# A change to a kernel

A Trainium2 kernel in Tile. Each change is traced through the code before it is run; then its result is given, and at the end why.

## The inputs

From the reference program:

~~~python
D_MODEL = 1024
BATCH = 1
SEQ = 256
DEPTH = 2
N_A_LAYERS = DEPTH // 2
N_B_LAYERS = DEPTH - N_A_LAYERS
RMS_EPS = 1e-6
RET_HEADS = D_MODEL // 256
RET_QK_DIM = D_MODEL // RET_HEADS
RET_V_DIM = 2 * D_MODEL // RET_HEADS
RET_IN_WIDTH = 6 * D_MODEL
RET_CHUNK = 128
RET_ROT_BASE = 10000.0
GN_EPS = 1e-6
ATT_HEADS = 16
ATT_HEAD_DIM = D_MODEL // ATT_HEADS
DIL_GROUPS = ((128, 1), (512, 4), (2048, 16))
N_GROUPS = 3
ATT_BLOCK = 128
ROPE_THETA = 500000.0
ROPE_DIMS = ATT_HEAD_DIM // 4
Q_WIDTH = N_GROUPS * ATT_HEADS * ATT_HEAD_DIM
D_FF = 2816
CONV_WIDTH = 3
MEM_LEN = 256
EPS = 1e-6
GLA_HEADS = 4
GLA_DV = 96
GLA_DK = 48
GLA_QK = GLA_HEADS * GLA_DK
GLA_WIDTH = GLA_HEADS * GLA_DV
GLA_GATE_RANK = 16
GLA_TAU = 16.0
GLA_CHUNK = 64
CONV_WIDTH_2 = 256
CONV_K = 3
MLA_HEADS = 6
MLA_NOPE = 64
MLA_ROPE = 32
MLA_V = 64
MLA_Q_RANK = 256
MLA_KV_RANK = 256
MLA_WIDTH = MLA_HEADS * MLA_V
ROPE_BASE = 10000.0
Q_BLOCK = 128
D_MIX = GLA_WIDTH + CONV_WIDTH_2 + MLA_WIDTH
def setup_inputs(seed=0):
    out = dict(first_inputs(seed))
    for name, value in second_inputs(seed + 1).items():
        if name != "x":
            out[name + "_2"] = value
    return out
def setup_inputs(seed=0):
    import zlib
    import numpy as np
    out = dict(_drawn_inputs(seed))
    spreads = {}
    factors = {'kv_norm': 3.264,
     'norm_ffn_post': 2.89,
     'ffn_conv_b': 2.833,
     'norm_mix_2': 4.492,
     'gla_b_gate_2': 44.078,
     'gla_norm_2': 64.0,
     'mla_q_norm_2': 8.0,
     'mla_kv_norm_2': 8.0,
     'norm_xattn_2': 29.041,
     'norm_mem_2': 27.652,
     'norm_final_2': 7.945}
    for name, (base, spread) in spreads.items():
        noise = np.random.default_rng([zlib.crc32(name.encode()), seed]).standard_normal(out[name].shape)
        drawn = base * np.exp(spread * noise) if base else spread * noise
        out[name] = __import__('jax').numpy.asarray(drawn.astype(out[name].dtype))
    for name, factor in factors.items():
        out[name] = (out[name] * factor).astype(out[name].dtype)
    return out
~~~

## The kernel

This version passes the check below. Parts that the changes do not touch are left out, as marked.

~~~python
from contextlib import ExitStack
import numpy as np
import concourse.bass as bass
import concourse.tile as tile
from concourse import mybir
from concourse._compat import with_exitstack
F32 = mybir.dt.float32
F32R = mybir.dt.float32r
BF16 = mybir.dt.bfloat16
I32 = mybir.dt.int32
AF = mybir.ActivationFunctionType
ALU = mybir.AluOpType
PSUM = bass.MemoryType.PSUM
T = 256
D = 1024
DFF = 2816
NFF = DFF // 128
EPS = 1e-6
NEG = -1.0e30
LNEXP = "natural_log_exp_and_others"
GAINS = {}
_off = 0
# ... lines 23 to 31 left out
NGAIN = _off
def _bc(ap, shape):
    return ap.to_broadcast(shape)
@with_exitstack
def tile_hybrid_decoder(ctx: ExitStack, tc: tile.TileContext, I, out, stages=None):
    nc = tc.nc
    act, dve, pool, pe = nc.scalar, nc.vector, nc.gpsimd, nc.tensor
    cst = ctx.enter_context(tc.tile_pool(name="cst", bufs=1))
    wraw = ctx.enter_context(tc.tile_pool(name="wraw", bufs=3))
    wsp = ctx.enter_context(tc.tile_pool(name="wsp", bufs=5))
    wk = ctx.enter_context(tc.tile_pool(name="wk", bufs=5))
    sm = ctx.enter_context(tc.tile_pool(name="sm", bufs=8))
    acc = ctx.enter_context(tc.tile_pool(name="acc", bufs=4, space=PSUM))
    def stage_pool(stack, name, bufs=1, **kw):
        return stack.enter_context(tc.tile_pool(name=name, bufs=bufs, reuse_waits="tile", **kw))
    class Banks:
        def __init__(self, pl, tags):
            self.pl, self.tags = pl, tags
        def tile(self, shape, dt, tag, name):
            tg, n = self.tags[tag]
            return self.pl.tile(shape, dt, tag=tg, name=name, bufs=n)
    x = [cst.tile([128, D], F32, name=f"x{t}") for t in range(2)]
    ident = cst.tile([128, 128], F32, name="ident")
    gains = cst.tile([128, NGAIN], F32, name="gains")
    nc.sync.dma_start(out=ident, in_=I["c_ident"])
    for t in range(2):
        nc.sync.dma_start(out=x[t], in_=I["x"][t * 128:(t + 1) * 128, :])
    act.dma_start(out=gains, in_=I["gains"])
    mhalf = cst.tile([128, 8], F32, name="mhalf")
    pool.memset(mhalf, -0.5)
    ones = cst.tile([128, 1], F32, name="ones")
    pool.memset(ones, 1.0)
    def gain(name, j):
        o, w = GAINS[name]
        return gains[:, o + j:o + j + 1]
    def wload(pieces, nk, nc_cols, g=None, g0=0):
        raw = wraw.tile([128, 2048], F32, tag="raw", name="raw")
# ... lines 69 to 76 left out
        for k0 in range(0, nk, per):
            n = min(per, nk - k0)
            h = wsp.tile([128, 1024], F32R, tag="h", name="wh")
            l = wsp.tile([128, 1024], F32R, tag="l", name="wl")
# ... lines 81 to 97 left out
    def mm3(ps, xh, xl, wh, wl, first, last, a_form):
        for i, (u, w) in enumerate(((xh, wh), (xl, wh), (xh, wl))):
            lt, r = (u, w) if a_form else (w, u)
            pe.matmul(ps, lhsT=lt, rhs=r, start=first and i == 0, stop=last and i == 2)
    def proj_a(xT, pieces, nk, ncols, g=None, g0=0, split=512, skew=False, finish=None, par=False):
        xh, xl = xT
        ng = ncols // split
        ps = [[acc.tile([128, 512], F32, tag="acc", name="pa") for _ in range(ng)] for _ in range(2)]
        kstep = min(nk, 2048 // ncols) if ncols in (256, 576, 768) else 4
        loaded = []
        for k0 in range(0, nk, kstep):
            n = min(kstep, nk - k0)
            w = wload([p[k0 * 128:(k0 + n) * 128, :] for p in pieces], n, ncols, g, g0 + k0)
            loaded.append((k0, n, w))
        if skew:
            order = [(t, li, k) for t in range(2) for li in range(len(loaded)) for k in range(loaded[li][1])]
        else:
            order = [(t, li, k) for li in range(len(loaded)) for k in range(loaded[li][1]) for t in range(2)]
        for t, li, k in order:
            k0, n, (hs, ls) = loaded[li]
            kk = k0 + k
            ts = slice(t, T, 2) if par else slice(t * 128, (t + 1) * 128)
            for c in range(ng):
                cs = slice(c * split, (c + 1) * split)
                mm3(ps[t][c][:, :split], xh[:, kk, ts], xl[:, kk, ts], hs[k][:, cs], ls[k][:, cs],
                    kk == 0, kk == nk - 1, True)
            if finish and kk == nk - 1:
                finish(t, ps[t])
        return ps
    def proj_b(xT, pieces, nk, ncols, g=None, g0=0):
        xh, xl = xT
        nj = ncols // 128
        ps = [acc.tile([128, 2, 256], F32, tag="acc", name="pb") for _ in range((nj + 1) // 2)]
# ... lines 131 to 139 left out
    def proj_out(zT, src, nk, g, finish):
        zh, zl = zT
        ps = [[acc.tile([128, 512], F32, tag="acc", name="po") for _ in range(2)] for _ in range(2)]
        def mms(t, k0, n, w):
            for c in range(2):
                hs, ls = w[c]
                for k in range(n):
                    kk = k0 + k
                    ts = slice(t * 128, (t + 1) * 128)
                    mm3(ps[t][c], zh[:, kk, ts], zl[:, kk, ts], hs[k], ls[k], kk == 0, kk == nk - 1, True)
        for k0 in range(0, nk, 4):
            w = [wload([src[k0 * 128:(k0 + 4) * 128, c * 512:(c + 1) * 512]], 4, 512, g, k0) for c in range(2)]
            if k0 + 4 < nk:
                for c in range(2):
                    hs, ls = w[c]
                    for k in range(4):
                        kk = k0 + k
                        for t in range(2):
                            ts = slice(t * 128, (t + 1) * 128)
                            mm3(ps[t][c], zh[:, kk, ts], zl[:, kk, ts], hs[k], ls[k], kk == 0, False, True)
            else:
                for t in range(2):
                    mms(t, k0, 4, w)
                    finish(t, ps[t])
    def rstd(ss, n):
        r = sm.tile([128, 8], F32, tag="rs", name="rs")
        pool.tensor_scalar(r[:, :n], ss, EPS, None, ALU.add)
        pool.tensor_tensor(out=r[:, :n], in0=r[:, :n], in1=mhalf[:, :n], op=ALU.pow)
        return r[:, :n]
    def split(hdst, ldst, src):
        act.copy(out=hdst, in_=src)
        dve.tensor_tensor(out=ldst, in0=src, in1=hdst.bitcast(F32), op=ALU.subtract)
    def stats(src):
        scr = wk.tile([128, D], BF16, tag="w", name="sq")
        ss = sm.tile([128, 1], F32, tag="ss", name="ss")
        act.activation(out=scr, in_=src, func=AF.Square, scale=1.0 / 32.0, accum_out=ss)
        return rstd(ss, 1)
    def transpose_in(src, t, pspool, tag, dst):
        dh, dl = dst
        ts = slice(t * 128, (t + 1) * 128)
        for j in range(2):
            ps = pspool.tile([128, 4, 128], F32, tag=tag, name="pt")
            for k in range(4):
                kk = 4 * j + k
                pe.transpose(ps[:, k, :], src[:, kk * 128:(kk + 1) * 128], ident)
            split(dh[:, 4 * j:4 * j + 4, ts], dl[:, 4 * j:4 * j + 4, ts], ps)
    def new_xT(name="xT"):
        return (cst.tile([128, 8, T], F32R, tag=name + "h", name=name + "h"),
                cst.tile([128, 8, T], F32R, tag=name + "l", name=name + "l"))
    def rows(rs, pspool, tag, dst):
        ps = pspool.tile([128, 512], F32, tag=tag, name="prow")
        for t in range(2):
            pe.matmul(ps[:, t * 128:(t + 1) * 128], lhsT=_bc(rs[t], [128, 128]), rhs=ident, start=True, stop=True)
        dve.tensor_copy(out=dst, in_=ps[:, :T])
        return dst
    def post_norm(t, ps, gpost):
        ss = sm.tile([128, 2], F32, tag="ss2", name="ss2")
        r = sm.tile([128, 1], F32, tag="ss", name="pr")
        ds = []
        for c in range(2):
            cs = slice(c * 512, (c + 1) * 512)
            scr = wk.tile([128, 512], BF16, tag="scr", name="scr", bufs=1)
            act.activation(out=scr, in_=ps[c], func=AF.Square, scale=1.0 / 32.0, accum_out=ss[:, c:c + 1])
            d = wk.tile([128, 512], F32, tag="w", name="dx")
# ... lines 204 to 214 left out
    def plain_add(t, ps):
        for c in range(2):
            cs = slice(c * 512, (c + 1) * 512)
            dve.tensor_tensor(out=x[t][:, cs], in0=x[t][:, cs], in1=ps[c], op=ALU.add)
    def load_row(pl, name, j):
        g = pl.tile([128, D], F32, name="grow")
        pool.dma_start(out=g, in_=I[name][j:j + 1, :].partition_broadcast(128)
                       if I[name].shape[0] > 1 else I[name].partition_broadcast(128))
        return g
    def silu_of(dst, src):
        log_sigmoid(dst, src)
        act.activation(out=dst, in_=dst, func=AF.Exp)
        dve.tensor_tensor(out=dst, in0=dst, in1=src, op=ALU.mult)
    def log_sigmoid(dst, src):
        act.activation(out=dst, in_=src, func=AF.Abs)
        act.activation(out=dst, in_=dst, func=AF.Exp, scale=-1.0)
        act.activation(out=dst, in_=dst, func=AF.Ln, bias=1.0)
        dve.scalar_tensor_tensor(out=dst, in0=src, scalar=0.0, in1=dst, op0=ALU.min, op1=ALU.subtract)
    def retention(before_out=None, after=()):
        st = ExitStack()
        zp = stage_pool(st, "rz", side="right")
        inner = ExitStack()
        p1 = stage_pool(inner, "r1")
        p2 = stage_pool(inner, "r2", bufs=2)
        ps = stage_pool(inner, "rps", bufs=4, space=PSUM)
        gpost = load_row(zp, "norm_mix_post", 0)
        cs = p1.tile([128, 2, T], F32, name="cs")
        nc.sync.dma_start(out=cs, in_=I["c_retcs"])
        dec = p1.tile([128, 4, 384], F32, name="dec")
        nc.sync.dma_start(out=dec, in_=I["c_dec"])
        zh = zp.tile([128, 16, T], F32R, name="zh")
        zl = zp.tile([128, 16, T], F32R, name="zl")
        xT = new_xT()
        rs = []
        for t in range(2):
            transpose_in(x[t], t, ps, "wk", xT)
            rs.append(stats(x[t]))
        rbc = rows(rs, ps, "wk", p1.tile([128, T], F32, name="rbc"))
        csr = p1.tile([128, 2, T], F32, name="csr")
        for i in range(2):
            dve.tensor_tensor(out=csr[:, i, :], in0=cs[:, i, :], in1=rbc, op=ALU.mult)
        win = I["ret_w_in"]
        dst = {}
        for h in range(4):
            if h % 2 == 0:
                for nm, base in (("q", 0), ("k", 1024)):
                    bk = proj_b(xT, [win[:, base + h * 256:base + h * 256 + 512]], 8, 512, "ret")
                    o = p1.tile([128, 4, T], F32, tag="qk" + nm, name="qk" + nm)
                    for i in range(2):
                        a = wk.tile([128, 2, T], F32, tag="w", name="ra")
                        b = wk.tile([128, 2, T], F32, tag="w", name="rb")
# ... lines 266 to 271 left out
                for i in range(2):
                    sp = ps.tile([128, 512], F32, tag="wk", name="sp")
# ... lines 274 to 280 left out
                    s = p2.tile([128, 384], F32, tag="st", name="st", bufs=3)
# ... lines 282 to 285 left out
            v = p2.tile([128, 2, 512], F32, tag="v", name="v")
            for t in range(2):
                act.activation(out=v[:, t, :], in_=va[t][0], func=AF.Copy, scale=rs[t])
            yn = p2.tile([128, 2, 512], F32, tag="yn", name="yn")
            for t in range(2):
                y = ps.tile([128, 512], F32, tag="wk", name="y")
# ... lines 292 to 296 left out
                bs = sm.tile([128, 6], F32, tag="bs", name="bs")
                mv = sm.tile([128, 2], F32, tag="mv", name="mv")
# ... lines 299 to 303 left out
            sg = p2.tile([128, 4, T], F32, tag="sg", name="sg")
# ... lines 305 to 308 left out
            for t in range(2):
                ts = slice(t * 128, (t + 1) * 128)
                yt = ps.tile([128, 4, 128], F32, tag="wk", name="yt")
                for f in range(4):
                    pe.transpose(yt[:, f, :], yn[:, t, f * 128:(f + 1) * 128], ident)
                z = wk.tile([128, 4, 128], F32, tag="w", name="z")
# ... lines 315 to 319 left out
        if use:
            use(after)
        st.close()
    def ffn(l):
        st = ExitStack()
        p1 = stage_pool(st, "f1")
        p2 = stage_pool(st, "f2", bufs=4)
        ps = stage_pool(st, "fps", bufs=4, space=PSUM)
        gpost = load_row(p1, "norm_ffn_post", l)
        xT = new_xT()
        rs = []
        for t in range(2):
            transpose_in(x[t], t, ps, "wk", xT)
            rs.append(stats(x[t]))
        rbc = rows(rs, ps, "wk", p1.tile([128, T], F32, name="rbc"))
        tc.keep_in_program_order(act.preload_act_table(AF.Gelu_apprx_tanh))
        dn = [[ps.tile([128, 512], F32, tag="wk", name="dn") for _ in range(2)] for _ in range(2)]
        up, down = I["ffn_w_up"][l], I["ffn_w_down"][l]
        cw, cb = f"cw{l}", f"cb{l}"
        def down_mms(group, finish=None):
            w = [wload([down[u * 256:(u + 1) * 256, :]], 2, 1024) for u, _, _ in group]
            for t in range(2):
                ts = slice(t * 128, (t + 1) * 128)
                for c in range(2):
                    c_ = slice(c * 512, (c + 1) * 512)
                    for (u, h, lo), (wh, wl) in zip(group, w):
                        for i in range(2):
                            mm3(dn[t][c], h[:, i, ts], lo[:, i, ts], wh[i][:, c_], wl[i][:, c_],
                                u == 0 and i == 0, u == 10 and i == 1, True)
                if finish:
                    finish(t)
        pend = []
        for u in range(11):
            bk = proj_b(xT, [up[:, u * 256:(u + 1) * 256], up[:, DFF + u * 256:DFF + (u + 1) * 256]], 8, 512,
                        f"ffn{l}")
            gp = p2.tile([128, 2, T + 2], F32, tag="gp", name="gp")
            dve.memset(gp[:, :, 0:2], 0.0)
            dve.tensor_tensor(out=gp[:, :, 2:], in0=bk[0], in1=_bc(rbc[:, None, :], [128, 2, T]), op=ALU.mult)
            cv = p2.tile([128, 2, T], F32, tag="cv", name="cv")
# ... lines 359 to 367 left out
            a = p2.tile([128, 2, T], F32, tag="a", name="a")
            dve.tensor_tensor(out=a, in0=bk[1], in1=cv, op=ALU.mult)
            ah = p2.tile([128, 2, T], F32R, tag="ah", name="ah")
            al = p2.tile([128, 2, T], F32R, tag="al", name="al")
# ... lines 372 to 378 left out
    def softmax_unit(sp, mask, scale, n0, p2, den, ng):
        s = p2.tile([128, 384], F32, tag="s", name="s")
        for t, (a, b) in enumerate(((0, 128), (128, 384))):
            dve.tensor_tensor_reduce(out=s[:, a:b], in0=sp[:, a:b], in1=mask[:, a:b], scale=-scale, scalar=3.0e38,
                                     op0=ALU.add, op1=ALU.min, accum_out=ng[t])
            act.activation(out=s[:, a:b], in_=s[:, a:b], func=AF.Exp, scale=-1.0, bias=ng[t], accum_out=den[t])
        return s
    def causal_heads(qT, kT, vv, mask, scale, p2, ps, nh, den, ng, finish):
        for h0 in range(0, nh, 4):
            n = min(4, nh - h0)
            o = ps.tile([128, 2, 4, 64], F32, tag="o", name="o")
            for h in range(h0, h0 + n):
                q, k = qT(h), kT(h)
                sp = ps.tile([128, 384], F32, tag="s", name="sp")
# ... lines 393 to 396 left out
                pt = ps.tile([128, 384], F32, tag="t", name="pT")
                for b in range(3):
                    pe.transpose(pt[:, b * 128:(b + 1) * 128], p[:, b * 128:(b + 1) * 128], ident)
                pT = p2.tile([128, 384], F32, tag="pT", name="pTs")
# ... lines 401 to 405 left out
    def rope(dst, nh, lo, half, C, S):
        a = sm.tile([128, 8, 2 * half], F32, tag=f"ropea{half}", name="ropea", bufs=2)[:, :nh, :]
        b = sm.tile([128, 8, 2 * half], F32, tag=f"ropeb{half}", name="ropeb", bufs=2)[:, :nh, :]
        d = dst[:, :, lo:lo + 2 * half]
        dve.tensor_tensor(out=a, in0=d, in1=_bc(C[:, None, :], [128, nh, 2 * half]), op=ALU.mult)
        dve.tensor_tensor(out=b[:, :, :half], in0=d[:, :, half:], in1=_bc(S[:, None, :half], [128, nh, half]),
                          op=ALU.mult)
        dve.tensor_tensor(out=b[:, :, half:], in0=d[:, :, :half], in1=_bc(S[:, None, half:], [128, nh, half]),
                          op=ALU.mult)
        dve.tensor_tensor(out=d, in0=a, in1=b, op=ALU.add)
    def dilated(before_out=None, after=()):
        st = ExitStack()
        zp = stage_pool(st, "az", side="right")
        inner = ExitStack()
        p1 = stage_pool(inner, "a1")
        p2 = stage_pool(inner, "a2", bufs=2)
        ps = Banks(stage_pool(inner, "aps", space=PSUM), {"s": ("s", 2), "t": ("t", 1), "o": ("o", 1), "wk": ("s", 2)})
        gpost = load_row(zp, "norm_mix_post", 1)
        m0 = p1.tile([128, 2, 256], F32, name="m0")
        nc.sync.dma_start(out=m0, in_=I["c_mask0"])
        m12 = p1.tile([128, 2, 128], F32, name="m12")
        nc.sync.dma_start(out=m12, in_=I["c_mask12"])
        rt = p1.tile([128, 2, 2, 16], F32, name="rt")
        nc.sync.dma_start(out=rt, in_=I["c_rope"])
        tc.keep_in_program_order(act.preload_act_table_set(LNEXP))
        zh = zp.tile([128, 8, T], F32R, name="zh")
        zl = zp.tile([128, 8, T], F32R, name="zl")
        xT = new_xT()
        rn = []
        for t in range(2):
            transpose_in(x[t], t, ps, "wk", xT)
            rn.append(stats(x[t]))
        rbc = rows(rn, ps, "wk", p1.tile([128, T], F32, name="rbc"))
        rp = p1.tile([128, 2], F32, name="rp")
        pt = ps.tile([128, 2, 128], F32, tag="t", name="prp")
        for r in range(2):
            pe.transpose(pt[:, r, :], rbc.rearrange("p (i r) -> p r i", r=2)[:, r, :], ident)
        dve.tensor_copy(out=rp, in_=pt[:, :, 0])
        rs = [rp[:, r:r + 1] for r in range(2)]
        wkv, wq = I["att_w_kv"], I["att_w_q"]
        def unit(pieces, g, ncols, finish):
            proj_a(xT, pieces, 8, ncols, g, split=ncols, par=True, skew=False, finish=finish)
        def heads_T(nh, dst):
            def fin(r, ps_, lo=0):
                d = wk.tile([128, 8, 64], F32, tag="w", name="kq")[:, :nh, :]
                act.activation(out=d, in_=ps_[0][:, lo:lo + nh * 64].rearrange("p (h d) -> p h d", h=nh),
                               func=AF.Copy, scale=rs[r])
                rope(d, nh, 0, 8, rt[:, r, 0, :], rt[:, r, 1, :])
                tp = ps.tile([128, 4, 128], F32, tag="t", name="pqk")
                for c in range(nh // 2):
                    pe.transpose(tp[:, c, :], d[:, 2 * c:2 * c + 2, :].rearrange("p h d -> p (h d)"), ident)
                dve.tensor_copy(out=dst[:, :, r * 128:(r + 1) * 128], in_=tp[:, :nh // 2, :])
            return fin
        def soft(sp, mask, dst, ng, den):
            dve.tensor_tensor_reduce(out=dst, in0=sp, in1=mask, scale=-0.125, scalar=3.0e38, op0=ALU.add,
                                     op1=ALU.min, accum_out=ng)
            act.activation(out=dst, in_=dst, func=AF.Exp, scale=-1.0, bias=ng, accum_out=den)
        for qd in range(4):
            cols = [slice(g * 1024 + qd * 256, g * 1024 + qd * 256 + 256) for g in range(3)]
            vcols = [slice(3072 + c.start, 3072 + c.stop) for c in cols]
            den = p2.tile([128, 3, 2, 4], F32, tag="den", name="den")
            ng = p2.tile([128, 3, 2, 4], F32, tag="ng", name="ng")
            kT = p1.tile([128, 4, T], F32, tag="kT", name="kT")
            qT = p1.tile([128, 4, T], F32, tag="qT", name="qT")
            unit([wkv[:, cols[1]], wkv[:, cols[2]]], "kv", 512, heads_T(8, kT))
            unit([wq[:, cols[1]], wq[:, cols[2]]], "attq", 512, heads_T(8, qT))
            p12 = [p2.tile([128, 2, 2, 128], F32, tag="p12", name="p12", bufs=5) for _ in range(4)]
            for g in (1, 2):
                for hp in range(2):
                    sps = [ps.tile([128, 512], F32, tag="s", name="sp") for _ in range(2)]
# ... lines 476 to 485 left out
            v12 = p2.tile([128, 2, 8, 64], F32, tag="v12", name="v12")
            def fin_v(r, ps_, v12=v12):
                act.activation(out=v12[:, r], in_=ps_[0].rearrange("p (h d) -> p h d", h=8), func=AF.Copy, scale=rs[r])
            unit([wkv[:, vcols[1]], wkv[:, vcols[2]]], "kv", 512, fin_v)
            kT0 = p1.tile([128, 2, T], F32, tag="kT0", name="kT0")
            qT0 = p1.tile([128, 2, T], F32, tag="qT0", name="qT0")
            v0 = p2.tile([128, 2, 4, 64], F32, tag="v0", name="v0")
            fk = heads_T(4, kT0)
            def fin_kv(r, ps_, v0=v0, fk=fk):
                act.activation(out=v0[:, r], in_=ps_[0][:, 256:512].rearrange("p (h d) -> p h d", h=4), func=AF.Copy,
                               scale=rs[r])
                fk(r, ps_)
            unit([wkv[:, cols[0]], wkv[:, vcols[0]]], "kv", 512, fin_kv)
            unit([wq[:, cols[0]]], "attq", 256, heads_T(4, qT0))
            p0 = [p2.tile([128, 2, 256], F32, tag="p0", name="p0", bufs=5) for _ in range(4)]
            for h in range(4):
                po, c = (h % 2) * 64, h // 2
                sp = ps.tile([128, 2, 256], F32, tag="s", name="sp0")
# ... lines 504 to 508 left out
            lse = sm.tile([128, 3, 2, 4], F32, tag="lse", name="lse", bufs=2)
            act.activation(out=lse, in_=den, func=AF.Ln)
            dve.tensor_tensor(out=lse, in0=lse, in1=ng, op=ALU.subtract)
            mx = sm.tile([128, 1, 2, 4], F32, tag="mx", name="mx", bufs=2)
# ... lines 513 to 518 left out
            dd = sm.tile([128, 3, 2, 4], F32, tag="dd", name="dd", bufs=2)
# ... lines 520 to 522 left out
            o = ps.tile([128, 2, T], F32, tag="o", name="o")
            for h in range(4):
# ... lines 525 to 530 left out
                tp = ps.tile([128, 2, 2, 128], F32, tag="t", name="pT0")
# ... lines 532 to 534 left out
                t0 = p2.tile([128, 2, 2, 128], F32, tag="pT", name="pT0s")
                act.copy(out=t0, in_=tp)
                tp = ps.tile([128, 2, 2, 128], F32, tag="t", name="pT12")
# ... lines 538 to 540 left out
                t12 = p2.tile([128, 2, 2, 128], F32, tag="pT", name="pT12s")
# ... lines 542 to 557 left out
        if use:
            use(after)
        st.close()
    kvm = {}
    def mem_prep(kvp):
        st = ExitStack()
        p1 = stage_pool(st, "mp1")
        ps = stage_pool(st, "mps", bufs=2, space=PSUM)
        mT = (p1.tile([128, 8, T], F32R, name="mTh"), p1.tile([128, 8, T], F32R, name="mTl"))
        rs = []
        for t in range(2):
            m = p1.tile([128, D], F32, tag="m", name="m")
            nc.sync.dma_start(out=m, in_=I["mem"][t * 128:(t + 1) * 128, :])
            transpose_in(m, t, ps, "wk", mT)
            rs.append(stats(m))
        rbc = rows(rs, ps, "wk", p1.tile([128, T], F32, name="rbcm"))
        def use(items):
            for what, l in items:
                if what == "k":
                    bk = proj_b(mT, [I["mem_wk"][l]], 8, 512, f"mem{l}")
                    k = kvp.tile([128, 4, T], F32, name=f"mk{l}")
                    for i in range(2):
                        dve.tensor_tensor(out=k[:, 2 * i:2 * i + 2, :], in0=bk[i],
                                          in1=_bc(rbc[:, None, :], [128, 2, T]), op=ALU.mult)
                    kvm["k", l] = k
                else:
                    pp = proj_a(mT, [I["mem_wv"][l]], 8, 512, f"mem{l}")
                    v = kvp.tile([128, 2, 512], F32, name=f"mv{l}")
                    for t in range(2):
                        act.activation(out=v[:, t, :], in_=pp[t][0], func=AF.Copy, scale=rs[t])
                    kvm["v", l] = v
            st.close()
        return use
    def mem_attn(l):
        st = ExitStack()
        p1 = stage_pool(st, "ma1")
        p2 = stage_pool(st, "ma2", bufs=2)
        ips = ExitStack()
        ps = stage_pool(ips, "maps", bufs=4, space=PSUM)
        xT = new_xT()
        rs = []
        for t in range(2):
            transpose_in(x[t], t, ps, "wk", xT)
            rs.append(stats(x[t]))
        k, v = kvm["k", l], kvm["v", l]
        zh = p1.tile([128, 4, T], F32R, name="zh")
        zl = p1.tile([128, 4, T], F32R, name="zl")
        sc = 1.0 / 128.0 ** 0.5
        def attend(t, pq):
            ts = slice(t * 128, (t + 1) * 128)
            q = wk.tile([128, 4, 128], F32, tag="w", name="mq")
            act.activation(out=q, in_=pq[0].rearrange("p (h d) -> p h d", h=4), func=AF.Copy, scale=rs[t])
            pt = ps.tile([128, 4, 128], F32, tag="wk", name="mqt")
            for c in range(4):
                pe.transpose(pt[:, c, :], q[:, c, :], ident)
            qT = p2.tile([128, 4, 128], F32, tag="mqT", name="mqT")
            act.copy(out=qT, in_=pt)
            den = sm.tile([128, 4], F32, tag="mden", name="mden", bufs=2)
            ng = sm.tile([128, 4], F32, tag="mng", name="mng", bufs=2)
            o = p2.tile([128, 4, 128], F32, tag="mo", name="mo")
            op = ps.tile([128, 4, 128], F32, tag="wk", name="mop")
            for i in range(2):
                sp = ps.tile([128, 2, T], F32, tag="wk", name="msp")
                for j in range(2):
                    pe.matmul(sp[:, j, :], lhsT=qT[:, 2 * i + j, :], rhs=k[:, 2 * i + j, :], start=True, stop=True)
                dve.tensor_reduce(out=ng[:, 2 * i:2 * i + 2], in_=sp, axis=mybir.AxisListType.X, op=ALU.max)
                dve.tensor_scalar(ng[:, 2 * i:2 * i + 2], ng[:, 2 * i:2 * i + 2], -sc, None, ALU.mult)
                p = p2.tile([128, 2, T], F32, tag="mp", name="mp")
                for j in range(2):
                    h = 2 * i + j
                    act.activation(out=p[:, j, :], in_=sp[:, j, :], func=AF.Exp, scale=sc, bias=ng[:, h:h + 1],
                                   accum_out=den[:, h:h + 1])
                pt = ps.tile([128, 2, 2, 128], F32, tag="wk", name="mpt")
                for j in range(2):
                    for b in range(2):
                        pe.transpose(pt[:, j, b, :], p[:, j, b * 128:(b + 1) * 128], ident)
                pT = p2.tile([128, 2, 2, 128], F32, tag="mpT", name="mpT")
                act.copy(out=pT, in_=pt)
                for j in range(2):
                    for b in range(2):
                        h = 2 * i + j
                        pe.matmul(op[:, h, :], lhsT=pT[:, j, b, :], rhs=v[:, b, h * 128:(h + 1) * 128],
                                  start=b == 0, stop=b == 1)
            dve.reciprocal(out=den, in_=den)
            dve.tensor_tensor(out=o, in0=op, in1=_bc(den[:, :, None], [128, 4, 128]), op=ALU.mult)
            pt = ps.tile([128, 4, 128], F32, tag="wk", name="mot")
            for c in range(4):
                pe.transpose(pt[:, c, :], o[:, c, :], ident)
            split(zh[:, :, ts], zl[:, :, ts], pt)
        proj_a(xT, [I["mem_wq"][l]], 8, 512, f"xa{l}", skew=True, finish=attend)
        ips.close()
        proj_out((zh, zl), I["mem_wo"][l], 4, None, plain_add)
        st.close()
    def mla_tables():
        C = cst.tile([128, 2, 32], F32, name="mlaC")
        S = cst.tile([128, 2, 32], F32, name="mlaS")
        pi = sm.tile([128, 2], I32, tag="pi", name="pi", bufs=1)
        nc.sync.dma_start(out=pi, in_=I["positions"])
        pf = sm.tile([128, 2, 1], F32, tag="pf", name="pf", bufs=1)
        dve.tensor_copy(out=pf, in_=pi[:, :, None])
        frq = sm.tile([128, 1, 16], F32, tag="frq", name="frq", bufs=1)
        nc.sync.dma_start(out=frq, in_=I["c_freq"])
        ang = sm.tile([128, 2, 16], F32, tag="ang", name="ang", bufs=1)
        dve.tensor_tensor(out=ang, in0=_bc(frq, [128, 2, 16]), in1=_bc(pf, [128, 2, 16]), op=ALU.mult)
        two_pi = 2.0 * np.pi
        c1 = 6.28125
        c2 = float(np.float32(np.round((two_pi - c1) * 2.0 ** 21) / 2.0 ** 21))
        c3 = float(np.float32(two_pi - c1 - c2))
        magic = 12582912.0
        lim = float(np.nextafter(np.float32(np.pi), np.float32(0)))
        for i, (shift, add) in enumerate(((0.25, np.pi / 2), (0.0, 0.0))):
            n = sm.tile([128, 2, 16], F32, tag="rn", name="rn", bufs=2)
            r = sm.tile([128, 2, 16], F32, tag="rr", name="rr", bufs=2)
            dve.tensor_scalar(n, ang, 1.0 / two_pi, shift, ALU.mult, ALU.add)
            dve.tensor_scalar(n, n, magic, None, ALU.add)
            dve.tensor_scalar(n, n, -magic, None, ALU.add)
            dve.scalar_tensor_tensor(out=r, in0=n, scalar=-c1, in1=ang, op0=ALU.mult, op1=ALU.add)
            dve.scalar_tensor_tensor(out=r, in0=n, scalar=-c2, in1=r, op0=ALU.mult, op1=ALU.add)
            dve.scalar_tensor_tensor(out=r, in0=n, scalar=-c3, in1=r, op0=ALU.mult, op1=ALU.add)
            dve.tensor_scalar(r, r, float(np.float32(add)), lim, ALU.add, ALU.min)
            dve.tensor_scalar(r, r, -lim, None, ALU.max)
            dst = C if i == 0 else S
            act.activation(out=dst[:, :, 16:32], in_=r, func=AF.Sin)
            dve.tensor_scalar(dst[:, :, 0:16], dst[:, :, 16:32], 1.0 if i == 0 else -1.0, None, ALU.mult)
        return C, S
    def mixer(l, tabs):
        C, S = tabs
        st = ExitStack()
        zp = stage_pool(st, "xz", side="right")
        inner = ExitStack()
        p1 = stage_pool(inner, "x1")
        p2 = stage_pool(inner, "x2", bufs=2)
        ps = Banks(stage_pool(inner, "xps", space=PSUM),
                   {"a": ("a", 2), "b": ("b", 1), "c": ("c", 1), "s": ("c", 1), "t": ("a", 2), "o": ("b", 1)})
        tc.keep_in_program_order(act.preload_act_table_set(LNEXP))
        zh = zp.tile([128, 8, T], F32R, name="zh")
        zl = zp.tile([128, 8, T], F32R, name="zl")
        sizes = {"s6": 1536, "s45": 1152, "m0": 1536, "m1": 1536, "at": 1024, "u": 516, "u2": 512}
        def shared(tag, shape, dt=F32):
            a = p1.tile([128, sizes[tag]], dt, tag=tag, name=tag)
            n = int(np.prod(shape))
            names = "abcd"[:len(shape)]
            pat = f"p ({' '.join(names)}) -> p {' '.join(names)}"
            return a[:, :n].rearrange(pat, **{names[i]: shape[i] for i in range(1, len(shape))})
        tri = p1.tile([128, 2, 128], F32, name="tri")
        nc.sync.dma_start(out=tri, in_=I["c_tri"])
        gm = p1.tile([128, 1, 128], I32, name="gm")
        nc.sync.dma_start(out=gm, in_=I["c_gmask"])
        cmask = p1.tile([128, 384], F32, name="cmask")
        nc.sync.dma_start(out=cmask, in_=I["c_causal"])
        wg = p1.tile([32, 192], F32, name="wg")
# ... lines 709 to 711 left out
        glT = p1.tile([32, T], F32, name="glT")
# ... lines 713 to 717 left out
        at = [at2[:, e] for e in range(2)]
        for e in range(2):
            pool.memset(at[e], 0.0)
        sbd = [p1.tile([128, 2, 192], F32, tag=f"S{c}", name="S") for c in range(3)]
        for c in range(3):
            pool.memset(sbd[c], 0.0)
        xT = new_xT()
        rs = []
        for t in range(2):
            transpose_in(x[t], t, ps, "a", xT)
            rs.append(stats(x[t]))
        rbc = rows(rs, ps, "a", p1.tile([128, T], F32, name="rbc"))
        rbc2 = _bc(rbc[:, None, :], [128, 2, T])
        w = I["w_in"][l]
        gm_ = f"mix{l}"
        qk = shared("s45", (2, 384))
        gv = p1.tile([128, 2, 384], F32, name="gv")
        lr = p1.tile([128, 2, 48], F32, name="lr")
        pa = proj_a(xT, [w[:, 512:784], w[:, 2704:2736]], 8, 304, gm_, split=304, skew=True)
        for t in range(2):
            act.activation(out=lr[:, t, :], in_=pa[t][0][:, 256:304], func=AF.Copy, scale=rs[t])
            act.activation(out=gv[:, t, 128:384], in_=pa[t][0][:, 0:256], func=AF.Copy, scale=rs[t])
        gt = ps.tile([128, 512], F32, tag="a", name="gt")
# ... lines 741 to 743 left out
        zz = ps.tile([128, 2, 192], F32, tag="a", name="zz")
# ... lines 745 to 748 left out
        bb = ps.tile([128, 2, 192], F32, tag="a", name="bb")
        bl = ps.tile([128, 2, 192], F32, tag="b", name="bl")
# ... lines 751 to 753 left out
        dc = ps.tile([128, 2, 2, 2], F32, tag="c", name="dc")
# ... lines 755 to 759 left out
        dcs = p1.tile([128, 2, 4], F32, name="dcs")
# ... lines 761 to 763 left out
        eb = wk.tile([128, 2, 192], F32, tag="w", name="eb")
        enb = wk.tile([128, 2, 192], F32, tag="w", name="enb")
        bs = wk.tile([128, 2, 192], F32, tag="w", name="bsb")
# ... lines 767 to 770 left out
        ee = wk.tile([128, 2, 192], F32, tag="w", name="ee")
# ... lines 772 to 776 left out
        def h4(ap):
            return ap.rearrange("p (h d) -> p h d", h=4)
# ... lines 779 to 783 left out
        qT = shared("u", (2, T))
        kT = shared("u2", (2, T))
        for src, dT in ((qd, qT), (ki, kT)):
            pt = ps.tile([128, 2, T], F32, tag="a", name="gpt")
# ... lines 788 to 792 left out
        for e in range(2):
            p0 = e * 64
            ap = ps.tile([128, 2, 2, 128], F32, tag="b", name="gap")
# ... lines 796 to 803 left out
        for c in range(3):
            r0, t = (c % 2) * 64, c // 2
            up = ps.tile([128, 2, 192], F32, tag="c", name="gup")
# ... lines 807 to 820 left out
        on = p1.tile([128, 2, 4, 96], F32, name="on")
        for t in range(2):
            o = ps.tile([128, 4, 96], F32, tag="b", name="go")
# ... lines 824 to 834 left out
            sq = wk.tile([128, 4, 96], F32, tag="w", name="gsq")
            act.activation(out=sq, in_=o, func=AF.Square, scale=96.0 ** -0.5)
            ss = sm.tile([128, 4], F32, tag="gss", name="gss")
# ... lines 838 to 843 left out
        ssp = ps.tile([128, 4], F32, tag="c", name="ssp")
        sqs = []
        for i in range(2):
            c_ = wk.tile([128, 2, T], F32, tag="w", name="lat")
            dve.tensor_tensor(out=c_, in0=bk[i], in1=rbc2, op=ALU.mult)
            sq = wk.tile([128, 2, T], F32, tag="w", name="lsq")
# ... lines 850 to 855 left out
        sss = sm.tile([128, 4], F32, tag="gss", name="sss")
# ... lines 857 to 860 left out
        vf = p1.tile([128, 2, 6, 64], F32, name="vf")
# ... lines 862 to 877 left out
        mT = []
        for i_, src in enumerate((qf, kf)):
            dT = shared(f"m{i_}", (6, T))
            for i in range(3):
                pt = ps.tile([128, 2, T], F32, tag="a", name="mpt")
# ... lines 883 to 888 left out
        den = sm.tile([128, 2, 8], F32, tag="xden", name="xden", bufs=1)
        ng = sm.tile([128, 2, 8], F32, tag="xng", name="xng", bufs=1)
        def fin(h0, n, o):
            rd = sm.tile([128, 2, 4], F32, tag="rd", name="rd", bufs=2)
            dve.reciprocal(out=rd[:, :, :n], in_=den[:, :, h0:h0 + n])
            for t in range(2):
                dve.tensor_tensor(out=om[:, t, h0:h0 + n, :], in0=o[:, t, :n, :],
                                  in1=_bc(rd[:, t, :n, None], [128, n, 64]), op=ALU.mult)
        causal_heads(lambda h: mT[0][0:96, h, :], lambda h: mT[1][0:96, h, :], lambda h, t: vf[:, t, h, :], cmask,
                     96.0 ** -0.5, p2, ps, 6, den, ng, fin)
        def gates(c0):
            bk = proj_b(xT, [w[:, c0:c0 + 384]], 8, 384, gm_)
            s = shared("at", (3, T))
            for i, n in ((0, 2), (1, 1)):
                g = wk.tile([128, 2, T], F32, tag="w", name="gg")[:, :n, :]
                dve.tensor_tensor(out=g, in0=bk[i][:, :n, :], in1=rbc2[:, :n, :], op=ALU.mult)
                silu_of(s[:, 2 * i:2 * i + n, :], g)
            return s
        def gated(src, s, k0):
            for t in range(2):
                ts = slice(t * 128, (t + 1) * 128)
                pt = ps.tile([128, 4, 128], F32, tag="a", name="pgt")
                fl = src[:, t].rearrange("p h d -> p (h d)")
                for c in range(3):
                    pe.transpose(pt[:, c, :], fl[:, c * 128:(c + 1) * 128], ident)
                z = wk.tile([128, 4, 128], F32, tag="w", name="gz")
                dve.tensor_tensor(out=z[:, :3, :], in0=pt[:, :3, :], in1=s[:, :3, ts], op=ALU.mult)
                split(zh[:, k0:k0 + 3, ts], zl[:, k0:k0 + 3, ts], z[:, :3, :])
# ... lines 917 to 924 left out
        cht = wk.tile([128, 2, T], F32, tag="w", name="cht")
        dve.tensor_tensor(out=cht, in0=bk[0], in1=rbc2, op=ALU.mult)
        dve.tensor_tensor(out=u[:, :, 2:], in0=u[:, :, 2:], in1=cht, op=ALU.mult)
        cg = wk.tile([128, 2, T], F32, tag="w", name="cg")
        dve.tensor_tensor(out=cg, in0=bk[1], in1=rbc2, op=ALU.mult)
        cs_ = wk.tile([128, 2, T], F32, tag="w", name="cs")
        silu_of(cs_, cg)
        dve.tensor_tensor(out=cbt, in0=cbt, in1=cs_, op=ALU.mult)
        cv = wk.tile([128, 2, T], F32, tag="w", name="ccv")
# ... lines 934 to 944 left out
    def proj_mix_out(zT, l):
        zh, zl = zT
        src = I["w_out"][l]
        ps = [[acc.tile([128, 512], F32, tag="acc", name="pm") for _ in range(2)] for _ in range(2)]
# ... lines 949 to 965 left out
    def prep():
        if not kvh:
            kvh.append(ctx.enter_context(tc.tile_pool(name="kvp", bufs=1, reuse_waits="tile")))
        return mem_prep(kvh[0])
# ... lines 970 to 986 left out
    if "fin" in want:
        gf = load_row(ctx.enter_context(tc.tile_pool(name="fin", bufs=1, reuse_waits="tile")), "norm_final", 0)
        for t in range(2):
            r = stats(x[t])
            for c in range(2):
                cs = slice(c * 512, (c + 1) * 512)
                o = wk.tile([128, 512], F32, tag="w", name="fo")
# ... lines 994 to 998 left out
def _cols(v):
    v = np.asarray(v)
    return np.ascontiguousarray(v.reshape(-1, 128).T)
# ... lines 1002 to 1033 left out
    same = (t_ // 64) == (c_ // 64)
# ... lines 1035 to 1072 left out
def kernel(**inputs):
# ... lines 1074 to 1077 left out
    I, feed = {}, {}
    for n, v in arrays.items():
        feed[f"in_{n}_dram"] = v
        I[n] = nc.dram_tensor(f"in_{n}_dram", v.shape, mybir.dt.from_np(v.dtype), kind="ExternalInput").ap()
    out = nc.dram_tensor("out_0_dram", (T, D), F32, kind="ExternalOutput").ap()
# ... lines 1083 to 1087 left out
~~~

## The check

Each version is built for the chip and then run in the instruction-level simulator with its race detector on. The run must end, and the outputs must be finite and agree with the reference within bounds. A version can fail by a data race, a semaphore race, a deadlock, NaN or inf, wrong values, a read of memory that it has not written, or a refusal by the build. The simulator fills memory that was never written with NaN and refuses most reads of bytes that still belong to an earlier tile. Tile gives a tile its slot at its first write; tiles of one tag take their slots in the order in which the code first writes them, while other ready work may be reordered; a deadlock over slots is found when the kernel is built. The race detector takes semaphore waits and drains, with what follows from them, as order. Queue order serves between TensorE's matmuls and transposes, except in the row-tile case below; on another engine it does not order a compute instruction's write after an earlier compute instruction's read, whatever the distance. It also counts as data races, when nothing orders them, two engines on one PSUM bank and 32-partition quadrant, reads included; two matmuls from different row tiles of one tiling mode into one bank and quadrant; and two Pool instructions in which different Q7 cores both read or both write the same 16 partitions, the cores being counted from each operand's start partition. A wait on an engine's compute instruction covers its earlier compute instructions. Most reads of SBUF or PSUM bytes last written under another tensor's name are refused, padding included.

## Change 1, to the kernel above

~~~diff
--- before.py
+++ after.py
@@ -44,12 +44,16 @@
     acc = ctx.enter_context(tc.tile_pool(name="acc", bufs=4, space=PSUM))
     def stage_pool(stack, name, bufs=1, **kw):
         return stack.enter_context(tc.tile_pool(name=name, bufs=bufs, reuse_waits="tile", **kw))
+    bank = ctx.enter_context(tc.tile_pool(name="bank", bufs=1, space=PSUM))
     class Banks:
-        def __init__(self, pl, tags):
-            self.pl, self.tags = pl, tags
+        def __init__(self, **tags):
+            self.tags = {"x0": (0, 1), "x1": (2, 3), "wk": (0, 1, 2, 3), **tags}
+            self.turn = {}
         def tile(self, shape, dt, tag, name):
-            tg, n = self.tags[tag]
-            return self.pl.tile(shape, dt, tag=tg, name=name, bufs=n)
+            ids = self.tags[tag]
+            n = self.turn.get(ids, 0)
+            self.turn[ids] = n + 1
+            return bank.tile(shape, dt, tag=f"b{ids[n % len(ids)]}", name=name)
     x = [cst.tile([128, D], F32, name=f"x{t}") for t in range(2)]
     ident = cst.tile([128, 128], F32, name="ident")
     gains = cst.tile([128, NGAIN], F32, name="gains")
@@ -236,7 +240,7 @@
         inner = ExitStack()
         p1 = stage_pool(inner, "r1")
         p2 = stage_pool(inner, "r2", bufs=2)
-        ps = stage_pool(inner, "rps", bufs=4, space=PSUM)
+        ps = Banks()
         gpost = load_row(zp, "norm_mix_post", 0)
         cs = p1.tile([128, 2, T], F32, name="cs")
         nc.sync.dma_start(out=cs, in_=I["c_retcs"])
@@ -247,9 +251,9 @@
         xT = new_xT()
         rs = []
         for t in range(2):
-            transpose_in(x[t], t, ps, "wk", xT)
+            transpose_in(x[t], t, ps, f"x{t}", xT)
             rs.append(stats(x[t]))
-        rbc = rows(rs, ps, "wk", p1.tile([128, T], F32, name="rbc"))
+        rbc = rows(rs, ps, "x0", p1.tile([128, T], F32, name="rbc"))
         csr = p1.tile([128, 2, T], F32, name="csr")
         for i in range(2):
             dve.tensor_tensor(out=csr[:, i, :], in0=cs[:, i, :], in1=rbc, op=ALU.mult)
@@ -324,16 +328,16 @@
         st = ExitStack()
         p1 = stage_pool(st, "f1")
         p2 = stage_pool(st, "f2", bufs=4)
-        ps = stage_pool(st, "fps", bufs=4, space=PSUM)
+        ps = Banks()
         gpost = load_row(p1, "norm_ffn_post", l)
         xT = new_xT()
         rs = []
         for t in range(2):
-            transpose_in(x[t], t, ps, "wk", xT)
+            transpose_in(x[t], t, ps, f"x{t}", xT)
             rs.append(stats(x[t]))
-        rbc = rows(rs, ps, "wk", p1.tile([128, T], F32, name="rbc"))
+        rbc = rows(rs, ps, "x0", p1.tile([128, T], F32, name="rbc"))
         tc.keep_in_program_order(act.preload_act_table(AF.Gelu_apprx_tanh))
-        dn = [[ps.tile([128, 512], F32, tag="wk", name="dn") for _ in range(2)] for _ in range(2)]
+        dn = [[ps.tile([128, 512], F32, tag=f"x{t}", name="dn") for _ in range(2)] for t in range(2)]
         up, down = I["ffn_w_up"][l], I["ffn_w_down"][l]
         cw, cb = f"cw{l}", f"cb{l}"
         def down_mms(group, finish=None):
@@ -419,7 +423,7 @@
         inner = ExitStack()
         p1 = stage_pool(inner, "a1")
         p2 = stage_pool(inner, "a2", bufs=2)
-        ps = Banks(stage_pool(inner, "aps", space=PSUM), {"s": ("s", 2), "t": ("t", 1), "o": ("o", 1), "wk": ("s", 2)})
+        ps = Banks(s=(2, 3), t=(0,), o=(1,))
         gpost = load_row(zp, "norm_mix_post", 1)
         m0 = p1.tile([128, 2, 256], F32, name="m0")
         nc.sync.dma_start(out=m0, in_=I["c_mask0"])
@@ -433,9 +437,9 @@
         xT = new_xT()
         rn = []
         for t in range(2):
-            transpose_in(x[t], t, ps, "wk", xT)
+            transpose_in(x[t], t, ps, f"x{t}", xT)
             rn.append(stats(x[t]))
-        rbc = rows(rn, ps, "wk", p1.tile([128, T], F32, name="rbc"))
+        rbc = rows(rn, ps, "x0", p1.tile([128, T], F32, name="rbc"))
         rp = p1.tile([128, 2], F32, name="rp")
         pt = ps.tile([128, 2, 128], F32, tag="t", name="prp")
         for r in range(2):
@@ -562,15 +566,15 @@
     def mem_prep(kvp):
         st = ExitStack()
         p1 = stage_pool(st, "mp1")
-        ps = stage_pool(st, "mps", bufs=2, space=PSUM)
+        ps = Banks()
         mT = (p1.tile([128, 8, T], F32R, name="mTh"), p1.tile([128, 8, T], F32R, name="mTl"))
         rs = []
         for t in range(2):
             m = p1.tile([128, D], F32, tag="m", name="m")
             nc.sync.dma_start(out=m, in_=I["mem"][t * 128:(t + 1) * 128, :])
-            transpose_in(m, t, ps, "wk", mT)
+            transpose_in(m, t, ps, f"x{t}", mT)
             rs.append(stats(m))
-        rbc = rows(rs, ps, "wk", p1.tile([128, T], F32, name="rbcm"))
+        rbc = rows(rs, ps, "x0", p1.tile([128, T], F32, name="rbcm"))
         def use(items):
             for what, l in items:
                 if what == "k":
@@ -592,12 +596,11 @@
         st = ExitStack()
         p1 = stage_pool(st, "ma1")
         p2 = stage_pool(st, "ma2", bufs=2)
-        ips = ExitStack()
-        ps = stage_pool(ips, "maps", bufs=4, space=PSUM)
+        ps = Banks()
         xT = new_xT()
         rs = []
         for t in range(2):
-            transpose_in(x[t], t, ps, "wk", xT)
+            transpose_in(x[t], t, ps, f"x{t}", xT)
             rs.append(stats(x[t]))
         k, v = kvm["k", l], kvm["v", l]
         zh = p1.tile([128, 4, T], F32R, name="zh")
@@ -645,7 +648,6 @@
                 pe.transpose(pt[:, c, :], o[:, c, :], ident)
             split(zh[:, :, ts], zl[:, :, ts], pt)
         proj_a(xT, [I["mem_wq"][l]], 8, 512, f"xa{l}", skew=True, finish=attend)
-        ips.close()
         proj_out((zh, zl), I["mem_wo"][l], 4, None, plain_add)
         st.close()
     def mla_tables():
@@ -687,8 +689,7 @@
         inner = ExitStack()
         p1 = stage_pool(inner, "x1")
         p2 = stage_pool(inner, "x2", bufs=2)
-        ps = Banks(stage_pool(inner, "xps", space=PSUM),
-                   {"a": ("a", 2), "b": ("b", 1), "c": ("c", 1), "s": ("c", 1), "t": ("a", 2), "o": ("b", 1)})
+        ps = Banks(a=(0, 1), b=(2,), c=(3,), s=(3,), t=(0, 1), o=(2,))
         tc.keep_in_program_order(act.preload_act_table_set(LNEXP))
         zh = zp.tile([128, 8, T], F32R, name="zh")
         zl = zp.tile([128, 8, T], F32R, name="zl")
@@ -724,9 +725,9 @@
         xT = new_xT()
         rs = []
         for t in range(2):
-            transpose_in(x[t], t, ps, "a", xT)
+            transpose_in(x[t], t, ps, f"x{t}", xT)
             rs.append(stats(x[t]))
-        rbc = rows(rs, ps, "a", p1.tile([128, T], F32, name="rbc"))
+        rbc = rows(rs, ps, "x0", p1.tile([128, T], F32, name="rbc"))
         rbc2 = _bc(rbc[:, None, :], [128, 2, T])
         w = I["w_in"][l]
         gm_ = f"mix{l}"
~~~

### Trace

1. Hunks in order.
   - Class hunk: adds a PSUM pool `bank` (bufs=1). `Banks` now maps a tag to a tuple of bank ids. A per-instance counter `turn[ids]` picks tag `b{ids[n % len(ids)]}`.
   - `retention`: pool "rps" (4 slots) becomes `Banks()`; `transpose_in` takes `x{t}`, `rows` takes `x0`; other tiles stay on "wk".
   - `ffn`: pool "fps" goes; `dn[t]` takes `x{t}`.
   - `dilated`: "aps" becomes s=(2, 3), t=(0,), o=(1,).
   - `mem_prep`: "mps" (2 slots) becomes `Banks()`.
   - `mem_attn`: "maps" (4 slots), `ips` and `ips.close()` go; all of `attend` stays on "wk", now ids (0, 1, 2, 3).
   - `mixer`: "xps" becomes a=(0, 1), b=(2,), c=(3,), s=(3,), t=(0, 1), o=(2,).

2. Does PSUM have room? `acc` takes 4 slots. `bank` has tags b0 to b3 with one slot each. The printed tiles are at most [128, 512] F32, which is 2048 bytes, one bank. 4 + 4 = 8 banks, and the Trainium skill's PSUM page gives 8 banks of 2 KiB per partition. The printed stage PSUM pools are all replaced, so the sum is exactly full and the space question closes.

3. What replaces the old choice of slot? Formerly a tag with four slots let a new tile take any freed slot. Now `tag=f"b{ids[n % len(ids)]}"` fixes the bank when `tile()` is called, each with a single slot. A tile that lives across four later "wk" calls therefore meets its own bank again. Each user has to be counted for long-lived tiles.

4. `retention`. `transpose_in` for t=0 takes x0 counts 0 and 1: b0, b1. For t=1, x1 gives b2, b3. `rows` is x0 count 2: b0, after the first transposed group was read by `split`. "wk" counts start at 0 under a different key, so the first `sp` goes to b0, after `prow`, whose `dve.tensor_copy` needs nothing later. The printed `sp`, `y` and `yt` each appear to be consumed shortly after being produced, but lines 274 to 319 are partly left out. No long-lived tile is printed here.

5. `ffn`. x0 counts: b0, b1 for transposes, b0 for `prow`. Then `dn[0]` gets counts 3 and 4: b1 and b0. `dn[1]` gets x1 counts 2 and 3: b2, b3. Could two accumulators meet in one bank? No, the four are b1, b0, b2, b3, and no later `ps.tile` is printed in `ffn`. The order of first writes is harmless too: the transposed groups and `prow` are read without needing `dn`.

6. `dilated`. "s" alternates b2, b3; "t" is b0 alone; "o" is b1 alone. The two `sps` of a pair take b2 and b3 together. `prp` waits for `prow` in b0, whose reader is `dve.tensor_copy`. In the head loop `o` sits in b1 while `pT0` and `pT12` turn through b0, each copied out to `t0` or `t12` before the next. The long-lived `o` does not share a bank with them. Lines 525 to 557 are partly left out.

7. `mem_prep`. Transposes and `prow` use b0 to b3 and then b0. Tiles of other stages in those banks are read by instructions that precede. `use` takes PSUM only from `acc`. Nothing is held there.

8. `mixer`. Key (0, 1) is shared by "a", "t", "x0", so the turns are joint. `gt`, `zz`, `bb` take alternate banks: `bb` gets `gt`'s, and `gt` is needed only to make `zz`'s input, as far as printed. `bl` is in b2, `dc` in b3. For `causal_heads`, `o` is b2, scores b3, `pT` on b0/b1, so `o` is outside the rotation of the others.

9. `mem_attn`, the remaining user of "wk" with a long-lived tile: `op`. `transpose_in` uses keys (0, 1) and (2, 3), so key (0, 1, 2, 3) is at 0 when `attend` for t=0 begins. The calls, in order:
   - `name="mqt"`: count 0, b0.
   - `name="mop"`: count 1, b1.
   - i=0, `name="msp"`: count 2, b2.
   - i=0, `name="mpt"`: count 3, b3.
   - i=1, `name="msp"`: count 4, b0. `mqt` was released by `act.copy(out=qT, in_=pt)`, so this is free.
   - i=1, `name="mpt"`: count 5, 5 % 4 = 1, b1.
   
   So the second `mpt` asks for the bank of `op`.

10. Is `op` released by then? `op` is first written at i=0 by `pe.matmul(op[:, h, :], lhsT=pT[:, j, b, :], ...)` for h = 0 and 1, which precedes the second `mpt`'s first write in the code. Tiles of one tag are first written in code order, so `op` owns b1 first. Its remaining accessors are the matmuls of h = 2 and 3 at i=1, and `dve.tensor_tensor(out=o, in0=op, ...)`. The release comes after all of them.

11. Can those finish without the second `mpt`? The i=1 matmuls read `pT`, filled by `act.copy(out=pT, in_=pt)` from the second `mpt`, which is written by `pe.transpose(pt[:, j, b, :], ...)`. That transpose needs b1. So transpose waits for `op`'s release, the release waits for the h = 2, 3 matmuls, these wait for `pT`, and `pT` waits for the transpose. The cycle is closed.

12. Could reordering help, with `mpt` i=1 written before `op`? Code order within tag b1 forbids it. Could another slot serve? bufs=1 on `bank` gives b1 only one. Formerly "maps" had four slots: with `op` in one, three remained for `msp` and `mpt`, and the cycle did not exist. For t=1 the counts start at 7: `mqt` b3, `mop` b0 (8), `msp` b1, `mpt` b2, `msp` b3, `mpt` b0 (13 % 4 = 1 would be b1, so a recount is due).

13. Correction to the last count: t=0 uses `mqt`, `mop`, two `msp`, two `mpt` and `mot`, which is 7 calls, counts 0 to 6. For t=1, `mqt` is 7 (b3), `mop` 8 (b0), `msp` 9 (b1), `mpt` 10 (b2), `msp` 11 (b3), `mpt` 12 (b0). `op` and the second `mpt` are again four calls apart, so the collision repeats. The count for t=0 in step 9 stands.

14. Weighing. The printed body of `attend` is complete between its first line and `split(zh...)`. The calls of `mem_attn` are in left-out lines, but the layer functions are what those lines drive. The cycle rests on the fixed modulo, the one slot per bank tag, the code order of first writes and the data chain of step 11, so it holds on every schedule, and it would be found when the slots are assigned at build. No race or wrong value comes earlier in the printed lines. The expected outcome is a slot deadlock on b1 between `mop` and the second `mpt`.

Verdict before the run: it deadlocks (chance of passing: 3 in 100).

### Result

The version deadlocked.

~~~text
DeadlockException: Deadlock detected!
Tile mpt_11593 (needed by I-11594, InstMatmult from kernel.py::636) is waiting for a slot of tag 'b1' of pool 'bank' (bufs=1); all of that tag's slots are held by mop_11565.
Tile wh_11873 (needed by I-11875, InstActivation from kernel.py::93) is waiting for a slot of tag 'h' of pool 'wsp' (bufs=5); all of that tag's slots are held by wh_11703, wh_11707, wh_11713, wh_11717, wh_11865.
Tile raw_12000 (needed by I-12001, InstDMACopy from kernel.py::77) is waiting for a slot of tag 'raw' (without tag= or offset=, a tile's tag is its name) of pool 'wraw' (bufs=3); all of that tag's slots are held by raw_11862, raw_11877, raw_11986.
If the tiles on a line above must be live at the same time, raise bufs= for their tag or give some of them another tag.
  line 1084, in kernel: with tile.TileContext(nc) as tc:
~~~

## Trying a fix

Steps 9 to 11 found this fault: `mpt_11593` waits for the one slot of 'b1' in pool 'bank', held by `mop_11565`; the `wh` and `raw` lines follow from it. `op` needs a bank outside the rotation that `attend` uses.

~~~diff
--- before.py
+++ after.py
@@ -597,5 +597,5 @@
         p1 = stage_pool(st, "ma1")
         p2 = stage_pool(st, "ma2", bufs=2)
-        ps = Banks()
+        ps = Banks(wk=(0, 1, 2), o=(3,))
         xT = new_xT()
         rs = []
@@ -619,5 +619,5 @@
             ng = sm.tile([128, 4], F32, tag="mng", name="mng", bufs=2)
             o = p2.tile([128, 4, 128], F32, tag="mo", name="mo")
-            op = ps.tile([128, 4, 128], F32, tag="wk", name="mop")
+            op = ps.tile([128, 4, 128], F32, tag="o", name="mop")
             for i in range(2):
                 sp = ps.tile([128, 2, T], F32, tag="wk", name="msp")
~~~

`op` gets b3. The six other tiles of `attend` take b0, b1, b2, b0, b1, b2, and each is read out before its bank comes round, for both values of t. The second `op` waits only for the first one's `dve.tensor_tensor`. The total stays at 8 banks. The printed lines of `retention`, `dilated` and `mixer` show no similar overlap. Chance of passing: 88 in 100.

The patched version passed the check.

The run confirms the cure in the build and in the simulator, though not on a chip. "`op` needs a bank outside the rotation" is too strong: calling `tile()` for `op` after the first `mpt` leaves three later calls in `attend`, fewer than four banks. "Waits only" holds for the bank; the second `op`'s first matmul also waits for `pT`. The patch adds little order, giving up the fourth bank for the other "wk" tiles of `attend`.

## Why change 1 failed

The deciding rule is in the code and the checker: `bufs=1` gives each bank tag one slot, kept until its tile's last accessor, and `Banks.tile` fixes the tag by call count, whether or not that bank is free. An accumulator cannot give up its bank to a tile that its own remaining matmuls need. Before the change, the "maps" pool had four interchangeable slots for "wk", so the second `mpt` could take any freed one.

On a chip. The build stops while the instructions are being ordered, so no program exists and nothing reaches a chip.

The trace in hindsight. Steps 9 to 11 decided it. One false count: step 12 says "13 % 4 = 1 would be b1" for the second `mpt` at t=1; the count is 12, so b0, as step 13 then corrected. Steps 4, 6 and 8 rested in part on left-out lines. The patched version leaves those stages' bank maps as change 1 set them and passes, so they hide no second deadlock. The trace named no second fault, and the run showed none.

To carry over. When a pool with interchangeable slots is replaced by a fixed rotation over single-slot banks, count the calls between a long-lived accumulator's `tile()` and its last reader. If a tile needed to finish it lands on the same bank and is first written after the accumulator's own first write, the build deadlocks.
